# A change to a kernel

A Trainium2 kernel in Tile for eight cores. Each change is traced through the code before it is run; then its result is given, and at the end why.

## The inputs

From the reference program:

~~~python
D_MODEL = 1024
BATCH = 1
SEQ = 1024
DEPTH = 1
MIX_WIDTH = D_MODEL
D_CONV = MIX_WIDTH // 2
D_SSM = MIX_WIDTH - D_CONV
CONV_HEAD_DIM = 64
CONV_HEADS = D_CONV // CONV_HEAD_DIM
CONV_WIDTH = 3
SSM_GROUP_CH = 16
SSM_GROUPS = D_SSM // SSM_GROUP_CH
SSM_STATE = 64
D_FF = 256 * ((8 * D_MODEL // 3 + 255) // 256)
N_MOD = 9
EPS = 1e-6
DT_MIN = 1e-3
DT_MAX = 1e-1
kernel_name = "hymba_conv_s5_macaron_adaln_layer"
~~~

The reference program's inputs, by name, type and shape, before any split over the cores:

~~~text
x: bfloat16 [1, 1024, 1024]
cond: bfloat16 [1, 1024]
w_mod: bfloat16 [1, 1024, 9216]
b_mod: bfloat16 [1, 9216]
ffn1_norm: bfloat16 [1, 1024]
ffn1_w_gate: bfloat16 [1, 1024, 2816]
ffn1_w_up: bfloat16 [1, 1024, 2816]
ffn1_w_down: bfloat16 [1, 2816, 1024]
mix_norm: bfloat16 [1, 1024]
w_in: bfloat16 [1, 1024, 2048]
conv_w: bfloat16 [1, 3, 512]
lambda_re: bfloat16 [1, 32, 64]
lambda_im: bfloat16 [1, 32, 64]
log_dt: bfloat16 [1, 32]
ssm_b_re: bfloat16 [1, 32, 64, 16]
ssm_b_im: bfloat16 [1, 32, 64, 16]
ssm_c_re: bfloat16 [1, 32, 16, 64]
ssm_c_im: bfloat16 [1, 32, 16, 64]
ssm_d: bfloat16 [1, 512]
glu_w: bfloat16 [1, 512, 512]
glu_b: bfloat16 [1, 512]
out_norm_conv: bfloat16 [1, 512]
out_norm_ssm: bfloat16 [1, 512]
w_out: bfloat16 [1, 1024, 1024]
ffn2_norm: bfloat16 [1, 1024]
ffn2_w_gate: bfloat16 [1, 1024, 2816]
ffn2_w_up: bfloat16 [1, 1024, 2816]
ffn2_w_down: bfloat16 [1, 2816, 1024]
final_norm: bfloat16 [1024]
~~~

## The kernel

This version passes the check below. Parts that the changes do not touch are left out, as marked.

~~~python
import math
from concourse import masks, mybir
import concourse.bass as bass
CORES = ("core_a", "core_b", "hbm")
G = [list(range(8))]
# ... lines 6 to 11 stand in the diff
        "cond": (None, c),
        "w_mod": (None, c, None),
# ... lines 14 to 19 left out
        "conv_w": (None, None, c),
# ... lines 21 to 29 left out
def kernel(tc, ins, outs):
    nc = tc.nc
    bf = mybir.dt.bfloat16
    f32 = mybir.dt.float32
    AF = mybir.ActivationFunctionType
# ... lines 35 to 55 stand in the diff
        P.memset(vrb[:], 0.0)
# ... lines 57 to 65 stand in the diff
        cond = ct("cond", [128, 1])
        for g in range(2):
            S.dma_start(
                out=ldt[64 * g : 64 * g + 64, :],
                in_=ins["log_dt"][0].rearrange("(t g) -> g t", g=2)[g].unsqueeze(0).to_broadcast([64, 2]),
# ... lines 71 to 76 stand in the diff
        wu.append(ct("wu1", [128, 8, 352]))
        for l in (1, 2):
# ... lines 79 to 98 stand in the diff
        wout = ct("wout", [128, 8, 1024])
        gluw = ct("gluw", [128, 9, 512])
        def gate(dst, src):
            V.tensor_copy(dst, src)
        def load_small(q):
            if q == 0:
# ... lines 105 to 148 stand in the diff
        def load_ffn2(q, src):
            if not wg[1:]:
                w2 = wk1.tile([128, 2, 8, 352], bf, name="late")
                wg.append(w2[:, 0])
                wu.append(w2[:, 1])
            if q == 2:
                gate(wd[1][0:1, 0, 0:1], src)
                gate(wd[1][0:1, 2, 0:1], src)
                load_dn(1)
            else:
                gate((wg, wu)[q][1][0:1, 0, 0:1], src)
                load_gu(1, q)
# ... lines 161 to 168 left out
        P.memset(gluw[64:128, 8, :], 0.0)
        eps1 = ct("eps1", [128, 1], f32)
        V.memset(eps1[:], EPS)
# ... lines 172 to 180 stand in the diff
                out=y.bitcast(i32), in0=ms.bitcast(i32), scalar1=-0.5, scalar2=float(0x5F1FFFF9), op0=mul, op1=add
            )
            for c0, c1 in ((1.68191391, -0.703952253), (1.5, -0.5)):
                if pool:
                    P.tensor_tensor(out=t, in0=y, in1=y, op=mul)
                    P.tensor_tensor(out=t, in0=t, in1=ms, op=mul)
                    P.tensor_scalar(out=t, in0=t, scalar1=c1, scalar2=c0, op0=mul, op1=add)
                    P.tensor_tensor(out=y, in0=t, in1=y, op=mul)
                else:
                    V.scalar_tensor_tensor(out=t, in0=y, scalar=c1, in1=y, op0=mul, op1=mul)
# ... lines 191 to 198 stand in the diff
        rs1 = [ct(f"rs1_{c}", [128, 8, 8, 32]) for c in range(NCH)]
        hb2a = ct("hb2a", [128, NCH, 2048])
        hb2 = [hb2a[:, c, :].rearrange("p (r k t) -> p r k t", r=8, k=8) for c in range(NCH)]
# ... lines 202 to 204 left out
        ym = [ct(f"ym_{c}", [128, 8, 32]) for c in range(NCH)]
        md = [ct(f"md{i}", [128, n], f32) for i, n in enumerate((16, 24, 32))]
        mr = [ct(f"mr{i}", [128, 8, n], f32) for i, n in enumerate((16, 24, 32))]
        bufs = [*hb1, *rs1, hb2a, fina, *ym, *mr]
# ... lines 209 to 217 stand in the diff
        INw = ct("INw", [128, 2, 2, 2, 128])
        CP = ct("CP", [128, 2, 2, 5, 64])
        Tm = ct("Tm", [128, 256])
        cosT = ct("cosT", [128, 2, 64], f32)
        sinT = ct("sinT", [128, 2, 64], f32)
        RL = ct("RL", [128, 2, 64], f32)
        car = ct("car", [128, 2, 2], f32)
        Sst = ct("Sst", [128, 2, 2, 65])
        st = es.enter_context(tc.sbuf_pool(name="sset", bufs=1))
        z = ct("z", [64, 1026])
        dcv = ct("dcv", [64, 3, 64])
        def s(name, shape, dt=f32):
            return st.tile(shape, dt, name=name)
        jn = s("jn", [128, NJ])
        WB = s("WB", [128, 2, 2, 4, 64], bf)
        def ssm_consts():
# ... lines 234 to 241 left out
            P.memset(CP[:], 0.0)
            V.memset(Tm[64:128, 0:64], 0.0)
        def ssm_setup():
            re, im = lre[:], lim[:]
            dt = s("dt", [128, 2])
            S.activation(out=dt[:], in_=ldt[:], func=AF.Exp)
# ... lines 248 to 250 left out
            S.activation(out=th[:], in_=a[:], func=AF.Tanh, scale=0.5)
            aj = s("aj", [128, 2, 9])
            for t in range(2):
# ... lines 254 to 260 stand in the diff
            wr = s("wr", [128, 2])
# ... lines 262 to 269 left out
            P.tensor_tensor(out=ang[:], in0=ang[:], in1=rnd[:], op=sub)
# ... lines 271 to 281 stand in the diff
            em = s("em", [128, 2])
# ... lines 283 to 286 left out
            P.tensor_tensor(out=nr[:], in0=em[:], in1=sc[:, 1, :, 1], op=mul)
            hs = s("hs", [128, 2])
# ... lines 289 to 295 stand in the diff
            P.tensor_tensor(out=tmp[:], in0=im, in1=im, op=mul)
# ... lines 297 to 303 left out
            P.tensor_tensor(out=tmp[:], in0=nr[:], in1=im, op=mul)
# ... lines 305 to 316 stand in the diff
            W4 = s("W4", [128, 2, 2, 4, 16])
            sh = [128, 4, 16]
            for t in range(2):
                cmul(
                    [W4[:, 0, t], W4[:, 1, t]],
                    Pw[:, 0, t, 5:9].unsqueeze(2).to_broadcast(sh),
                    Pw[:, 1, t, 5:9].unsqueeze(2).to_broadcast(sh),
                    Bb[:, 0, t].unsqueeze(1).to_broadcast(sh),
# ... lines 325 to 331 stand in the diff
                T.transpose(pc[:], Cc[:, i].rearrange("p d c -> p (d c)"), ident[0:64, 0:64])
# ... lines 333 to 339 stand in the diff
                cmul(
                    [CL[:, 0, t], CL[:, 1, t]],
                    Pw[:, 0, t, 0:5].unsqueeze(2).to_broadcast(sh5),
                    Pw[:, 1, t, 0:5].unsqueeze(2).to_broadcast(sh5),
                    Ct[:, 0, t].unsqueeze(1).to_broadcast(sh5),
# ... lines 345 to 359 stand in the diff
                    for i in range(2):
                        T.transpose(
                            pw[:, t, i, :],
                            WB[:, t, i, 2 * half : 2 * half + 2, :].rearrange("p n c -> p (n c)"),
# ... lines 364 to 370 stand in the diff
                for i in range(2):
                    T.matmul(
                        pk[:],
                        WB[:, t, i, 2:4, :].rearrange("p n c -> p (n c)"),
                        CP[:, t, i, 0:3, :].rearrange("p n c -> p (n c)"),
                        start=(n == 0),
# ... lines 377 to 383 stand in the diff
            S.activation(out=k1[64:128], in_=pk[64:128, 0:64], func=AF.Copy)
# ... lines 385 to 389 left out
            )
# ... lines 391 to 398 stand in the diff
        V.tensor_copy(c2[:, 0:1], cact[:])
        V.tensor_tensor(out=c2[:, 1:2], in0=cact[:], in1=c2[:, 0:1], op=sub)
        mod = ct("mod", [128, 72], f32)
        vc = ct("vc", [128, 128], f32)
        MR = ((0, 16), (16, 24), (40, 32))
        def modpart(i):
            lo, n = MR[i]
            pm = psm.tile([128, 32, 2], f32, name="sm")
            w = (wm0[:], wm1[:, 0:3072], wm1[:, 3072:7168])[i]
            for j in range(n):
                T.matmul(pm[:, j, :], w[:, 128 * j : 128 * j + 128], c2[:], start=True, stop=True)
            V.tensor_reduce(out=md[i][:], in_=pm[:, 0:n, :], axis=AX.X, op=add)
            send(mr[i][:], md[i][:], repeat="R p j -> S p R j")
        def modsum(i):
            lo, n = MR[i]
            V.tensor_reduce(out=mod[:, lo : lo + n], in_=mr[i][:].rearrange("p r j -> p j r"), axis=AX.X, op=add)
            V.tensor_tensor(out=mod[:, lo : lo + n], in0=mod[:, lo : lo + n], in1=vc[:, lo : lo + n], op=add)
        sq0 = wk1.tile([128, 1024], bf, name="red4")
        sq1 = wk1.tile([128, 1024], bf, name="sq1")
        ss0 = ct("ss0", [128, 2], f32)
        S.activation(out=sq0[:], in_=x0[:, 0, :], func=AF.Square, accum_out=ss0[:, 0:1])
# ... lines 420 to 423 left out
        V.tensor_scalar(out=ss0[:], in0=ss0[:], scalar1=1.0 / 1024, scalar2=EPS, op0=mul, op1=add)
        rs0 = rsqrt(ss0[:], 128, 2)
        V.tensor_scalar(out=x0[:, 1, :], in0=x0[:, 1, :], scalar1=rs0[:, 1:2], scalar2=None, op0=mul)
        V.tensor_scalar(out=x0[:, 0, :], in0=x0[:, 0, :], scalar1=rs0[:, 0:1], scalar2=None, op0=mul)
        pv = psm.tile([128, 80], bf, name="sm")
# ... lines 429 to 440 left out
        V.scalar_tensor_tensor(out=A1[:], in0=mod[:, 8:16], scalar=1.0, in1=vc[:, 72:80], op0=add, op1=mul)
        hc0 = hb1[0][:].rearrange("p r k t -> p (r k t)").rearrange("p (k t) -> p k t", k=8)
        for k in (0, 4, 1, 5, 2, 6, 3, 7):
            src = p0[k // 4][:, k % 4, :]
            if k < 4:
                S.activation(out=hc0[:, k, :], in_=src, func=AF.Identity, scale=A1[:, k : k + 1], bias=mod[:, k : k + 1])
            else:
                V.tensor_scalar(out=hc0[:, k, :], in0=src, scalar1=A1[:, k : k + 1], scalar2=mod[:, k : k + 1], op0=mul, op1=add)
        xsa = ct("xsa", [128, NCH, 8, 32], f32)
        xs = [xsa[:, c] for c in range(NCH)]
        def own():
            xsq = wk1.tile([128, 1024], bf, name="red4")
            ssum = ct("ssum", [128, 1], f32)
            S.activation(out=xsq[:], in_=xo[:], func=AF.Square, accum_out=ssum[:])
            V.tensor_scalar(out=ssum[:], in0=ssum[:], scalar1=1.0 / 1024, scalar2=EPS, op0=mul, op1=add)
# ... lines 456 to 462 stand in the diff
            h1 = wk.tile([128, 3, 8, 32], bf, name="snd")
            for k in range(8):
                src = pn[:, k, 32:128].rearrange("p (c t) -> p c t", c=3)
# ... lines 466 to 472 stand in the diff
            S.activation(
                out=xsa[:].rearrange("p c k t -> p k c t"), in_=px[:].rearrange("p k (c t) -> p k c t", c=NCH), func=AF.Copy
            )
        def vec_rest():
            pv = psm.tile([128, 48], bf, name="sm")
            T.transpose(pv[:], vrb[:], ident[0:48, 0:48])
            V.tensor_copy(vc[:, 80:128], pv[:])
        G1, A2, A3, G3 = [ct(n, [128, 8], f32) for n in ("G1", "A2", "A3", "G3")]
        Bh = ct("Bh", [128, 2, 8, 2])
        bmix = ct("bmix", [128, 2], f32)
# ... lines 483 to 489 stand in the diff
            V.tensor_copy(Bh[:, 0, :, 0], mod[:, 24:32])
# ... lines 491 to 497 stand in the diff
            V.tensor_copy(Bh[:, 1, :, 0], mod[:, 48:56])
            V.tensor_tensor(out=Bh[:, 1, :, 1], in0=mod[:, 48:56], in1=Bh[:, 1, :, 0], op=sub)
        def bias_mix():
            pb = psm.tile([128, 2, 2], f32, name="sm")
            for j in range(2):
                for k in range(8):
                    T.matmul(
                        pb[:, j, :],
                        win[:, k, 2 * j : 2 * j + 2, :].rearrange("p a b -> p (a b)"),
                        Bh[:, 0, k, :],
                        start=(k == 0),
                        stop=(k == 7),
                    )
            V.tensor_reduce(out=bmix[:], in_=pb[:], axis=AX.X, op=add)
        def bias_ffn2(q):
            w = (wg, wu)[q][1]
            pb = psm.tile([128, 3, 2], f32, name="sm")
            for f in range(3):
                for k in range(8):
                    T.matmul(
                        pb[: FS[f], f, :], w[:, k, 128 * f : 128 * f + FS[f]], Bh[:, 1, k, :], start=(k == 0), stop=(k == 7)
                    )
            V.tensor_reduce(out=bff[:, q, 0:2], in_=pb[:, 0:2, :], axis=AX.X, op=add)
            V.tensor_reduce(out=bff[0:96, q, 2:3], in_=pb[0:96, 2:3, :], axis=AX.X, op=add)
        snd = {}
        act = {}
        def ffn_gu(l, c, f):
            fs = FS[f]
            if f == 0:
                act[l, c] = wk.tile([128, 3, 256], bf, name="act")
            ps = pmm.tile([128, 2, 256], f32, name="mm")
            for j, w in enumerate((wg[l], wu[l])):
                for k in range(8):
                    if (l, c) == (0, 0):
                        o, rhs = ps[:fs, j, :], hc0[:, k, :]
                    else:
                        o, rhs = ps[:fs, j, :].rearrange("p (r t) -> p r t", r=8), (hb1, hb3)[l][c][:, :, k, :]
                    T.matmul(o, w[:, k, 128 * f : 128 * f + fs], rhs, start=(k == 0), stop=(k == 7))
            sg = wk.tile([128, 256], bf, name="sg")
            a = act[l, c][:fs, f, :]
            if l:
                S.activation(out=sg[:fs], in_=ps[:fs, 0, :], func=AF.Silu, bias=bff[:fs, 0, f : f + 1])
                V.scalar_tensor_tensor(out=a, in0=ps[:fs, 1, :], scalar=bff[:fs, 1, f : f + 1], in1=sg[:fs], op0=add, op1=mul)
            else:
                S.activation(out=sg[:fs], in_=ps[:fs, 0, :], func=AF.Silu)
                V.tensor_tensor(out=a, in0=sg[:fs], in1=ps[:fs, 1, :], op=mul)
        def ffn_dn(l, c, q):
            if q == 0:
                snd[l, c] = wk.tile([128, 8, 8, 32], bf, name="snd")
            ps = pdn.tile([128, 2, 256], f32, name="dn")
            for j in range(2):
                kd = 2 * q + j
                for f in range(3):
                    fs = FS[f]
                    T.matmul(
                        ps[:, j, :],
                        wd[l][:fs, f, 128 * kd : 128 * kd + 128],
                        act[l, c][:fs, f, :],
                        start=(f == 0),
                        stop=(f == 2),
                    )
            if (l, c) == (0, 0):
                S.activation(
                    out=snd[l, c][:, :, 2 * q : 2 * q + 2, :].rearrange("p s k t -> p k s t"),
                    in_=ps[:].rearrange("p k (s t) -> p k s t", s=8),
                    func=AF.Copy,
                )
# ... lines 565 to 576 stand in the diff
            return col.unsqueeze(2).to_broadcast([128, 8, n])
        def add_partials(rc, Gt, x):
            a = wk1.tile([128, 4, 256], bf, name="red4")
            v = rc.rearrange("p r k t -> p r (k t)")
            V.tensor_tensor(out=a[:], in0=v[:, 0:4], in1=v[:, 4:8], op=add)
            b = wk1.tile([128, 2, 256], bf, name="red2")
            V.tensor_tensor(out=b[:], in0=a[:, 0:2], in1=a[:, 2:4], op=add)
            d = wk1.tile([128, 8, 32], f32, name="red1")
            V.tensor_tensor(out=d[:].rearrange("p k t -> p (k t)"), in0=b[:, 0], in1=b[:, 1], op=add)
            if Gt is not None:
                V.tensor_tensor(out=d[:], in0=d[:], in1=bc(Gt), op=mul)
            V.tensor_tensor(out=x, in0=x, in1=d[:], op=add)
        def square(x):
            sq = wk.tile([128, 8, 32], bf, name="sq")
            S.activation(out=sq[:], in_=x, func=AF.Square)
            return sq
        def norm_send(x, sq, A, dst, pool):
            xa = wk.tile([128, 8, 32], f32, name="xa")
            P.tensor_tensor(out=xa[:], in0=x, in1=bc(A), op=mul)
# ... lines 596 to 609 stand in the diff
            x = xs[c]
            add_partials(rs2[c][:], None, x)
# ... lines 612 to 625 stand in the diff
                out=fo[sl, 512:1024], in0=pt[1][:].rearrange("p k d -> p (k d)"), scalar1=rr, scalar2=None, op0=mul
# ... lines 627 to 635 stand in the diff
                for k in range(8):
                    T.matmul(
                        ps[:, j, :].rearrange("p (r t) -> p r t", r=8),
                        win[:, k, 2 * j : 2 * j + 2, :].rearrange("p a b -> p (a b)"),
# ... lines 640 to 643 left out
            u2 = wk.tile([128, 2, 64], bf, name="u2")
            uv = ps[64:128, 1, :].rearrange("p (j m e) -> p e m j", m=2, e=2)
            for e in range(2):
                S.activation(out=u2[64 * e : 64 * e + 64], in_=uv[:, e], func=AF.Identity, bias=bmix[64:128, 1:2])
            cg = wk1.tile([64, 256], f32, name="cg")
            S.activation(out=cg[:], in_=ps[64:128, 0, :], func=AF.Identity, bias=bmix[64:128, 0:1])
            bg = wk1.tile([64, 256], f32, name="bg")
# ... lines 651 to 662 stand in the diff
            cb = cosT[:].unsqueeze(1).to_broadcast([128, 2, 2, 64])
            sb = sinT[:].unsqueeze(1).to_broadcast([128, 2, 2, 64])
            V.tensor_tensor(out=pc[:], in0=pi[:], in1=cb, op=mul)
            V.tensor_tensor(out=qs[:], in0=pi[:], in1=sb, op=mul)
            V.tensor_tensor(out=rot[:, 0], in0=pc[:, 0], in1=qs[:, 1], op=add)
            V.tensor_tensor(out=rot[:, 1], in0=pc[:, 1], in1=qs[:, 0], op=sub)
            sc_ = wk1.tile([128, 2, 2, 64], f32, name="scn")
            for i in range(2):
                for t in range(2):
                    V.tensor_tensor_scan(
                        out=sc_[:, i, t, :], data0=RL[:, t, :], data1=rot[:, i, t, :], initial=car[:, i, t : t + 1], op0=mul, op1=add
                    )
            V.tensor_tensor(out=pc[:], in0=sc_[:], in1=cb, op=mul)
            V.tensor_tensor(out=qs[:], in0=sc_[:], in1=sb, op=mul)
            if c:
                V.tensor_copy(Sst[:, :, :, 0:1], car[:].unsqueeze(3))
            V.tensor_tensor(out=Sst[:, 0, :, 1:65], in0=pc[:, 0], in1=qs[:, 1], op=sub)
# ... lines 680 to 696 stand in the diff
            for m in range(2):
                for t in range(2):
                    for i in range(2):
                        T.matmul(
                            py[:, m, :],
                            CP[:, t, i, 2 * m + 1 : 2 * m + 3, :].rearrange("p n c -> p (n c)"),
# ... lines 703 to 706 left out
            y2 = wk1.tile([128, 128], f32, name="y2")
            S.activation(out=y2[:], in_=py[:].rearrange("p m j -> p (m j)"), func=AF.Square)
            yy = wk1.tile([128, 128], f32, name="yy")
# ... lines 710 to 720 left out
        def mix_out(c):
            y = ym[c]
            pg = psm.tile([128, 4, 32], f32, name="sm")
            for m in range(4):
                T.matmul(pg[:, m, :], gluw[64:128, 8, 128 * m : 128 * m + 128], ones2[64:128, :], start=True, stop=False)
                for r_ in range(8):
                    T.matmul(
                        pg[:, m, :],
                        gluw[64:128, r_, 128 * m : 128 * m + 128],
# ... lines 730 to 733 left out
            sg = wk1.tile([128, 4, 2, 32], f32, name="sgl")
            for e in range(2):
                S.activation(out=sg[64:128, :, e, :], in_=pg[64 * e : 64 * e + 64], func=AF.Tanh, scale=0.25)
            yv = y[64:128].rearrange("p r t -> p (r t)")
            V.scalar_tensor_tensor(
                out=yv, in0=sg[64:128].rearrange("p m e t -> p (m e t)"), scalar=1.0, in1=yv, op0=add, op1=mul
            )
# ... lines 741 to 756 stand in the diff
                    T.matmul(po[:, kd, :], wout[:, r_, 128 * kd : 128 * kd + 128], yn[:, r_, :], start=(r_ == 0), stop=(r_ == 7))
            t = wk1.tile([128, 8, 32], f32, name="t32")
# ... lines 759 to 846 stand in the diff
~~~

## The check

Each version is built for the chip and then run in the instruction-level simulator with its race detector on. The run must end, and the outputs must be finite and agree with the reference within bounds. A version can fail by a data race, a semaphore race, a deadlock, NaN or inf, wrong values, a read of memory that it has not written, or a refusal by the build. The simulator fills memory that was never written with NaN and refuses most reads of bytes that still belong to an earlier tile. Tile gives a tile its slot at its first write; tiles of one tag take their slots in the order in which the code first writes them, while other ready work may be reordered; a deadlock over slots is found when the kernel is built.

## Change 1, to the kernel above

~~~diff
--- before.py
+++ after.py
@@ -6,6 +6,41 @@
 NCH = 4
 FS = (128, 128, 96)
 EPS = 1e-6
+ORDER = None
+SLOT = {}
+BUFS = {
+    "ps": (1, 512, 8),
+    "snd": (0, 2048, 2),
+    "sg": (0, 256, 3),
+    "act": (0, 768, 3),
+    "rq_y": (1, 32, 4),
+    "rq_t": (1, 32, 4),
+    "ms": (1, 32, 4),
+    "sq": (0, 256, 3),
+    "xa": (1, 256, 2),
+    "hsnd": (0, 256, 2),
+    "xg": (0, 256, 2),
+    "u2": (0, 128, 2),
+    "yc": (0, 256, 2),
+    "red4": (0, 1024, 2),
+    "red2": (0, 512, 2),
+    "red1": (1, 256, 2),
+    "sq1": (0, 1024, 1),
+    "late": (0, 7168, 1),
+    "cg": (1, 256, 2),
+    "bg": (1, 256, 2),
+    "pc": (1, 256, 2),
+    "qs": (1, 256, 2),
+    "rot": (1, 256, 2),
+    "scn": (1, 256, 2),
+    "y2": (1, 128, 2),
+    "yy": (1, 128, 2),
+    "sgl": (1, 256, 2),
+    "yg": (1, 256, 2),
+    "yn": (0, 256, 2),
+    "t32": (1, 256, 2),
+    "cm_u": (1, 80, 2),
+}
 def input_shard_spec():
     c = CORES
     return {
@@ -35,21 +70,61 @@
     OP = mybir.AluOpType
     AX = mybir.AxisListType
     mul, add, sub = OP.mult, OP.add, OP.subtract
-    V, S, P, T = nc.vector, nc.scalar, nc.gpsimd, nc.tensor
+    atoms = []
+    direct = [True]
+    class Rec:
+        def __init__(self, eng, key):
+            self.eng, self.key = eng, key
+        def __getattr__(self, m):
+            fn = getattr(self.eng, m)
+            def call(*a, **k):
+                if direct[0]:
+                    return fn(*a, **k)
+                if self.key == "T" and atoms and atoms[-1][0] == "T" and len(atoms[-1]) < 9:
+                    atoms[-1].append(lambda: fn(*a, **k))
+                else:
+                    atoms.append([self.key, lambda: fn(*a, **k)])
+            return call
+    V, S, P, T, D = [Rec(e, k) for e, k in zip((nc.vector, nc.scalar, nc.gpsimd, nc.tensor, nc.sync), "VSPTD")]
+    def cut():
+        if atoms:
+            atoms.append(["-"])
     out = outs[0]
     from contextlib import ExitStack
     es = ExitStack()
     with es:
         cst = es.enter_context(tc.sbuf_pool(name="cst", bufs=1))
-        wk = es.enter_context(tc.sbuf_pool(name="wk", bufs=2))
-        wk1 = es.enter_context(tc.sbuf_pool(name="wk1", bufs=1))
-        pmm = es.enter_context(tc.psum_pool(name="pmm", bufs=3))
-        pdn = es.enter_context(tc.psum_pool(name="pdn", bufs=2))
-        psm = es.enter_context(tc.psum_pool(name="psm", bufs=3))
+        psp = es.enter_context(tc.psum_pool(name="psp", bufs=1))
         i32 = mybir.dt.int32
         def ct(name, shape, dt=bf):
             return cst.tile(shape, dt, name=name)
         es.enter_context(tc.manual_schedule())
+        class Slots:
+            def __init__(self, psum):
+                self.psum, self.base, self.n = psum, {}, {}
+            def tile(self, shape, dt, name):
+                tag = "ps" if self.psum else name
+                kind, size, bufs = BUFS[tag]
+                if tag not in self.base:
+                    pool = psp if self.psum else cst
+                    self.base[tag] = [pool.tile([128, size], (bf, f32)[kind], name=f"{tag}{i}") for i in range(bufs)]
+                    self.n[tag] = 0
+                i = self.n[tag]
+                self.n[tag] += 1
+                b = self.base[tag][SLOT[tag][i] if tag in SLOT else i % bufs]
+                n = 1
+                for d in shape[1:]:
+                    n *= d
+                v = b[:]
+                if kind and dt == bf:
+                    v = v.bitcast(bf)
+                v = v[0 : shape[0], 0:n]
+                if len(shape) > 2:
+                    ax = "abcde"[: len(shape) - 1]
+                    v = v.rearrange(f"p ({' '.join(ax)}) -> p {' '.join(ax)}", **dict(zip(ax, shape[1:])))
+                return v
+        wk = wk1 = Slots(False)
+        pmm = pdn = psm = Slots(True)
         ident = ct("ident", [128, 128])
         masks.make_identity(nc, ident[:])
         vrb = ct("vrb", [48, 128])
@@ -57,9 +132,9 @@
         x0 = wk.tile([128, 2, 1024], bf, name="snd")
         wm0 = ct("wm0", [128, 2048])
         wm1 = wk1.tile([128, 7168], bf, name="late")
-        nc.sync.dma_start(out=x0[:, 0, :], in_=ins["x"][0][0:128, :])
-        nc.sync.dma_start(out=wm0[:], in_=ins["w_mod"][0][:, 0:2048])
-        nc.sync.dma_start(out=x0[:, 1, :], in_=ins["x"][0][128:256, :])
+        D.dma_start(out=x0[:, 0, :], in_=ins["x"][0][0:128, :])
+        D.dma_start(out=wm0[:], in_=ins["w_mod"][0][:, 0:2048])
+        D.dma_start(out=x0[:, 1, :], in_=ins["x"][0][128:256, :])
         ldt = ct("ldt", [128, 2])
         lre = ct("lre", [128, 2])
         lim = ct("lim", [128, 2])
@@ -71,6 +146,7 @@
             )
         S.dma_start(out=lre[:], in_=ins["lambda_re"][0].rearrange("(t g) p -> (g p) t", t=2))
         S.dma_start(out=cond[:], in_=ins["cond"].rearrange("a p -> p a"))
+        S.dma_start(out=lim[:], in_=ins["lambda_im"][0].rearrange("(t g) p -> (g p) t", t=2))
         vra = ct("vra", [80, 128])
         wg, wu, wd = [], [], []
         wg.append(ct("wg1", [128, 8, 352]))
@@ -79,20 +155,20 @@
             wd.append(ct(f"wd{l}", [128, 3, 1024]))
         def load_gu(l, q):
             nm = ("gate", "up")[q]
-            nc.sync.dma_start(out=(wg, wu)[q][l][:, :, :], in_=ins[f"ffn{l+1}_w_{nm}"][0].rearrange("(k p) f -> p k f", p=128))
+            D.dma_start(out=(wg, wu)[q][l][:, :, :], in_=ins[f"ffn{l+1}_w_{nm}"][0].rearrange("(k p) f -> p k f", p=128))
         def load_dn(l):
             d = ins[f"ffn{l+1}_w_down"][0]
-            nc.sync.dma_start(out=wd[l][:, 0:2, :], in_=d[0:256, :].rearrange("(f p) d -> p f d", p=128))
-            nc.sync.dma_start(out=wd[l][0:96, 2, :], in_=d[256:352, :])
+            D.dma_start(out=wd[l][:, 0:2, :], in_=d[0:256, :].rearrange("(f p) d -> p f d", p=128))
+            D.dma_start(out=wd[l][0:96, 2, :], in_=d[256:352, :])
         load_gu(0, 0)
-        nc.sync.dma_start(out=vra[0:72, :], in_=ins["b_mod"][0].rearrange("(m p) -> m p", p=128))
+        D.dma_start(out=vra[0:72, :], in_=ins["b_mod"][0].rearrange("(m p) -> m p", p=128))
         pid = nc.sync.partition_id()
         xo = ct("xo", [128, 1024])
         x4 = ins["x"][0].rearrange("(c s t) d -> s c t d", c=NCH, s=8)
         for c in range(NCH):
-            nc.sync.dma_start(out=xo[32 * c : 32 * c + 32, :], in_=x4[bass.ds(pid, 1), c].squeeze(0))
+            D.dma_start(out=xo[32 * c : 32 * c + 32, :], in_=x4[bass.ds(pid, 1), c].squeeze(0))
         load_gu(0, 1)
-        nc.sync.dma_start(out=vra[72:80, :], in_=ins["ffn1_norm"][0].rearrange("(m p) -> m p", p=128))
+        D.dma_start(out=vra[72:80, :], in_=ins["ffn1_norm"][0].rearrange("(m p) -> m p", p=128))
         Bc = ct("Bc", [128, 2, 2, 16])
         Cc = ct("Cc", [64, 2, 2, 64])
         win = ct("win", [128, 8, 4, 64])
@@ -105,44 +181,43 @@
                 r = 0
                 for nm in ("mix_norm", "ffn2_norm", "final_norm"):
                     src = ins[nm] if nm == "final_norm" else ins[nm][0]
-                    nc.sync.dma_start(out=vrb[r : r + 8, :], in_=src.rearrange("(m p) -> m p", p=128))
+                    D.dma_start(out=vrb[r : r + 8, :], in_=src.rearrange("(m p) -> m p", p=128))
                     r += 8
-                nc.sync.dma_start(out=vrb[24:32, 0:64], in_=ins["out_norm_conv"][0].rearrange("(m p) -> m p", p=64))
-                nc.sync.dma_start(out=vrb[24:32, 64:128], in_=ins["out_norm_ssm"][0].rearrange("(m p) -> m p", p=64))
-                nc.sync.dma_start(
+                D.dma_start(out=vrb[24:32, 0:64], in_=ins["out_norm_conv"][0].rearrange("(m p) -> m p", p=64))
+                D.dma_start(out=vrb[24:32, 64:128], in_=ins["out_norm_ssm"][0].rearrange("(m p) -> m p", p=64))
+                D.dma_start(
                     out=vrb[32:33, :].rearrange("a (t c) -> a t c", t=2),
                     in_=ins["ssm_d"][:].unsqueeze(1).to_broadcast([1, 2, 64]),
                 )
-                nc.sync.dma_start(out=vrb[33:36, 0:64], in_=ins["conv_w"][0])
+                D.dma_start(out=vrb[33:36, 0:64], in_=ins["conv_w"][0])
             else:
                 for i, nm in enumerate(("re", "im")):
-                    nc.sync.dma_start(out=Bc[:, i], in_=ins[f"ssm_b_{nm}"][0].rearrange("(t g) p c -> (g p) t c", t=2))
-                    nc.sync.dma_start(
+                    D.dma_start(out=Bc[:, i], in_=ins[f"ssm_b_{nm}"][0].rearrange("(t g) p c -> (g p) t c", t=2))
+                    D.dma_start(
                         out=Cc[:, i],
                         in_=ins[f"ssm_c_{nm}"][0].rearrange("g c p -> (g c) p").unsqueeze(1).to_broadcast([64, 2, 64]),
                     )
         load_dn(0)
         load_small(0)
-        nc.sync.dma_start(out=lim[:], in_=ins["lambda_im"][0].rearrange("(t g) p -> (g p) t", t=2))
         def load_wmod(q, src):
             lo = (2048, 3584, 5120, 7168, 9216)[q]
             hi = (2048, 3584, 5120, 7168, 9216)[q + 1]
             if src is not None:
                 gate(wm1[0:1, lo - 2048 : lo - 2047], src)
-            nc.sync.dma_start(out=wm1[:, lo - 2048 : hi - 2048], in_=ins["w_mod"][0][:, lo:hi])
+            D.dma_start(out=wm1[:, lo - 2048 : hi - 2048], in_=ins["w_mod"][0][:, lo:hi])
         w5 = ins["w_in"][0].rearrange("(k p) (t s j) -> s t p k j", p=128, t=4, s=8)
         def load_win(t, src):
             gate(win[0:1, 0, t, 0:1], src)
-            nc.sync.dma_start(out=win[:, :, t, :], in_=w5[bass.ds(pid, 1), t].squeeze(0))
+            D.dma_start(out=win[:, :, t, :], in_=w5[bass.ds(pid, 1), t].squeeze(0))
         def load_glu(src):
             gate(gluw[64:65, 0, 0:1], src)
-            nc.sync.dma_start(out=gluw[64:128, 0:8, :], in_=ins["glu_w"][0].rearrange("(r p) d -> p r d", p=64))
-            nc.sync.dma_start(out=gluw[64:65, 8, :], in_=ins["glu_b"][:])
+            D.dma_start(out=gluw[64:128, 0:8, :], in_=ins["glu_w"][0].rearrange("(r p) d -> p r d", p=64))
+            D.dma_start(out=gluw[64:65, 8, :], in_=ins["glu_b"][:])
         def load_wout(h, src):
             wo = ins["w_out"][0]
             b, q = h % 2, h // 2
             gate(wout[64 * b : 64 * b + 1, 4 * q, 0:1], src)
-            nc.sync.dma_start(
+            D.dma_start(
                 out=wout[64 * b : 64 * b + 64, 4 * q : 4 * q + 4, :],
                 in_=wo[512 * b + 256 * q : 512 * b + 256 * q + 256].rearrange("(r p) d -> p r d", p=64),
             )
@@ -172,9 +247,9 @@
         epsv = ct("epsv", [128, 1], f32)
         V.memset(epsv[0:64], EPS)
         V.memset(epsv[64:128], 16.0 * EPS)
-        def rsqrt(ms, p, n, pool=False):
+        def rsq(ms, p, n, pool=False):
             y = wk.tile([128, 32], f32, name="rq_y")
-            t = wk1.tile([128, 32], f32, name="rq_t")
+            t = wk.tile([128, 32], f32, name="rq_t")
             y, t = y[0:p, 0:n], t[0:p, 0:n]
             E = P if pool else V
             E.tensor_scalar(
@@ -191,8 +266,9 @@
                     V.tensor_tensor(out=t, in0=t, in1=ms, op=mul)
                     V.scalar_tensor_tensor(out=y, in0=t, scalar=c0, in1=y, op0=add, op1=mul)
             return y
+        rsqrt = rsq
         def mean_eps(ps, p, n):
-            ms = wk1.tile([128, 32], f32, name="ms")
+            ms = wk.tile([128, 32], f32, name="ms")
             S.activation(out=ms[0:p, 0:n], in_=ps, func=AF.Identity, scale=1.0 / 1024, bias=eps1[0:p, :])
             return ms[0:p, 0:n]
         hb1 = [ct(f"hb1_{c}", [128, 8, 8, 32]) for c in range(NCH)]
@@ -209,9 +285,11 @@
         cc = es.enter_context(tc.collective(replica_groups=G, shared_outs=[b[:] for b in bufs], sems=31))
         slots = iter(cc.sems)
         def send(dst, src, **kw):
-            sem = next(slots)
-            inc = cc.remote_dma_broadcast_einops(dst, src, remote_sem=sem, **kw)
-            cc.wait_inc(sem, inc, acquire=[dst])
+            def go():
+                sem = next(slots)
+                inc = cc.remote_dma_broadcast_einops(dst, src, remote_sem=sem, **kw)
+                cc.wait_inc(sem, inc, acquire=[dst])
+            atoms.append(["P", go])
         NJ = 74
         TW = 2.0 * math.pi
         MAGIC = 12582912.0
@@ -254,7 +332,6 @@
                 V.tensor_scalar(out=aj[:, t], in0=jn[:, 0:9], scalar1=a[:, t : t + 1], scalar2=None, op0=mul)
             rk = s("rk", [128, 2, 9])
             S.activation(out=rk[:], in_=aj[:], func=AF.Exp)
-            yield
             w = s("w", [128, 2])
             P.tensor_tensor(out=w[:], in0=im, in1=dt[:], op=mul)
             P.tensor_scalar(out=w[:], in0=w[:], scalar1=1.0 / TW, scalar2=None, op0=mul)
@@ -271,11 +348,10 @@
             P.tensor_scalar(out=ang[:], in0=ang[:], scalar1=0.4999999, scalar2=-0.4999999, op0=OP.min, op1=OP.max)
             sc = s("sc", [128, 2, 2, NJ])
             S.activation(out=sc[:], in_=ang[:], func=AF.Sin, scale=TW)
-            yield
-            P.tensor_copy(sinT[:], sc[:, 0, :, 10:74])
-            P.tensor_copy(cosT[:], sc[:, 1, :, 10:74])
+            V.tensor_copy(sinT[:], sc[:, 0, :, 10:74])
+            V.tensor_copy(cosT[:], sc[:, 1, :, 10:74])
             for t in range(2):
-                P.tensor_copy(RL[:, t], rk[:, t, 4:5].to_broadcast([128, 64]))
+                V.tensor_copy(RL[:, t], rk[:, t, 4:5].to_broadcast([128, 64]))
             Pw = s("Pw", [128, 2, 2, 9])
             P.tensor_tensor(out=Pw[:, 0], in0=rk[:], in1=sc[:, 1, :, 0:9], op=mul)
             P.tensor_tensor(out=Pw[:, 1], in0=rk[:], in1=sc[:, 0, :, 0:9], op=mul)
@@ -289,7 +365,6 @@
             P.tensor_tensor(out=hs[:], in0=sc[:, 0, :, 9], in1=sc[:, 0, :, 9], op=mul)
             V.scalar_tensor_tensor(out=nr[:], in0=hs[:], scalar=-2.0, in1=nr[:], op0=mul, op1=add)
             ni = Pw[:, 1, :, 1]
-            yield
             m2 = s("m2", [128, 2])
             tmp = s("tmp", [128, 2])
             P.tensor_tensor(out=m2[:], in0=re, in1=re, op=mul)
@@ -305,12 +380,11 @@
             P.tensor_tensor(out=q[:, 1], in0=q[:, 1], in1=tmp[:], op=sub)
             P.tensor_tensor(out=q[:], in0=q[:], in1=m2[:].unsqueeze(1).to_broadcast([128, 2, 2]), op=mul)
             def cmul(o, xr, xi, yr, yi, shape):
-                u = s("cm_u", shape)
+                u = wk.tile(shape, f32, name="cm_u")
                 for oo, p0, p1, p2, p3, f in ((o[0], xr, yr, xi, yi, sub), (o[1], xr, yi, xi, yr, add)):
                     P.tensor_tensor(out=oo, in0=p0, in1=p1, op=mul)
                     P.tensor_tensor(out=u[:], in0=p2, in1=p3, op=mul)
                     P.tensor_tensor(out=oo, in0=oo, in1=u[:], op=f)
-            yield
             Bb = s("Bb", [128, 2, 2, 16])
             qb = [q[:, i].unsqueeze(2).to_broadcast([128, 2, 16]) for i in range(2)]
             cmul([Bb[:, 0], Bb[:, 1]], qb[0], qb[1], Bc[:, 0], Bc[:, 1], [128, 2, 16])
@@ -325,7 +399,6 @@
                     Bb[:, 1, t].unsqueeze(1).to_broadcast(sh),
                     sh,
                 )
-            yield
             Ct = s("Ct", [128, 2, 2, 16])
             for i in range(2):
                 pc = psm.tile([128, 64], bf, name="sm")
@@ -333,7 +406,6 @@
                 pcv = pc[:].rearrange("p (t g c) -> p t g c", t=2, g=2)
                 for g in range(2):
                     V.tensor_copy(Ct[64 * g : 64 * g + 64, i], pcv[64 * g : 64 * g + 64, :, g, :])
-            yield
             CL = s("CL", [128, 2, 2, 5, 16])
             sh5 = [128, 5, 16]
             for t in range(2):
@@ -345,15 +417,13 @@
                     Ct[:, 1, t].unsqueeze(1).to_broadcast(sh5),
                     sh5,
                 )
-            yield
             for i in range(2):
                 for t in range(2):
                     for g in range(2):
                         pp = slice(64 * g, 64 * g + 64)
                         cs = slice(16 * (2 * t + g), 16 * (2 * t + g) + 16)
-                        P.tensor_copy(WB[pp, t, i, :, cs], W4[pp, i, t])
-                        P.tensor_scalar(out=CP[pp, t, i, :, cs], in0=CL[pp, i, t], scalar1=(1.0, -1.0)[i], scalar2=None, op0=mul)
-            yield
+                        V.tensor_copy(WB[pp, t, i, :, cs], W4[pp, i, t])
+                        V.tensor_scalar(out=CP[pp, t, i, :, cs], in0=CL[pp, i, t], scalar1=(1.0, -1.0)[i], scalar2=None, op0=mul)
             for half in range(2):
                 pw = psm.tile([128, 2, 2, 128], bf, name="sm")
                 for t in range(2):
@@ -364,7 +434,6 @@
                             ident[:],
                         )
                 S.activation(out=INw[:, half], in_=pw[:], func=AF.Copy)
-            yield
             pk = psm.tile([128, 192], f32, name="sm")
             n = 0
             for t in range(2):
@@ -377,7 +446,6 @@
                         stop=(n == 3),
                     )
                     n += 1
-            yield
             k0 = s("k0", [64, 64])
             S.activation(out=k0[:], in_=pk[64:128, 0:64], func=AF.Copy)
             k1 = s("k1", [128, 64])
@@ -391,8 +459,10 @@
             for w in range(3):
                 P.tensor_scalar(out=dcv[:, w, :], in0=ident[0:64, 0:64], scalar1=vc[0:64, 113 + w : 114 + w], scalar2=None, op0=mul)
         ssm_consts()
-        su_gen = ssm_setup()
-        next(su_gen)
+        load_small(1)
+        load_wmod(0, None)
+        load_wmod(1, None)
+        direct[0] = False
         cact = ct("cact", [128, 1], f32)
         S.activation(out=cact[:], in_=cond[:], func=AF.Silu)
         c2 = ct("c2", [128, 2])
@@ -456,7 +526,6 @@
             rst0 = rsqrt(ssum[:], 128, 1)
             xn = wk1.tile([128, 1024], bf, name="sq1")
             V.tensor_scalar(out=xn[:], in0=xo[:], scalar1=rst0, scalar2=None, op0=mul)
-            yield
             pn = psm.tile([128, 8, 128], bf, name="sm")
             for k in range(8):
                 T.transpose(pn[:, k, :], xn[:, 128 * k : 128 * k + 128], ident[:])
@@ -466,7 +535,6 @@
                 V.tensor_scalar(out=h1[:, :, k, :], in0=src, scalar1=A1[:, k : k + 1], scalar2=mod[:, k : k + 1], op0=mul, op1=add)
             for c in range(1, NCH):
                 send(hb1[c][:], h1[:, c - 1], repeat="R p k t -> S p R k t")
-            yield
             px = psm.tile([128, 8, 128], bf, name="sm")
             for k in range(8):
                 T.transpose(px[:, k, :], xo[:, 128 * k : 128 * k + 128], ident[:])
@@ -483,7 +551,6 @@
         bff = ct("bff", [128, 2, 3], f32)
         def mods2():
             modpart(1)
-            yield
             modsum(1)
             V.tensor_scalar(out=G1[:], in0=mod[:, 16:24], scalar1=0.5, scalar2=None, op0=mul)
             V.scalar_tensor_tensor(out=A2[:], in0=mod[:, 32:40], scalar=1.0, in1=vc[:, 80:88], op0=add, op1=mul)
@@ -491,7 +558,6 @@
             V.tensor_tensor(out=Bh[:, 0, :, 1], in0=mod[:, 24:32], in1=Bh[:, 0, :, 0], op=sub)
         def mods3():
             modpart(2)
-            yield
             modsum(2)
             V.scalar_tensor_tensor(out=A3[:], in0=mod[:, 56:64], scalar=1.0, in1=vc[:, 88:96], op0=add, op1=mul)
             V.tensor_scalar(out=G3[:], in0=mod[:, 64:72], scalar1=0.5, scalar2=None, op0=mul)
@@ -565,12 +631,11 @@
                 return
             for j in range(2):
                 kd = 2 * q + j
-                S.activation(
-                    out=snd[l, c][:, :, kd, :],
-                    in_=ps[:, j, :].rearrange("p (s t) -> p s t", s=8),
-                    func=AF.Copy,
-                    scale=(G1, G3)[l][:, kd : kd + 1],
-                )
+                o, i, gn = snd[l, c][:, :, kd, :], ps[:, j, :].rearrange("p (s t) -> p s t", s=8), (G1, G3)[l][:, kd : kd + 1]
+                if q == 1:
+                    V.tensor_scalar(out=o, in0=i, scalar1=gn, scalar2=None, op0=mul)
+                else:
+                    S.activation(out=o, in_=i, func=AF.Copy, scale=gn)
         def rs_send(l, c):
             send((rs1, rs2)[l][c][:], snd[l, c][:], rearrange="R p S k t -> S p R k t")
         def bc(col, n=32):
@@ -596,14 +661,13 @@
             pst = psm.tile([128, 32], f32, name="sm")
             for k in range(8):
                 T.matmul(pst[:], ones[:], sq[:, k, :], start=(k == 0), stop=(k == 7))
-            rr = rsqrt(mean_eps(pst[:], 128, 32), 128, 32, pool)
+            rr = rsq(mean_eps(pst[:], 128, 32), 128, 32, pool)
             h = wk.tile([128, 8, 32], bf, name="hsnd")
             V.tensor_tensor(out=h[:], in0=xa[:], in1=rr.unsqueeze(1).to_broadcast([128, 8, 32]), op=mul)
             send(dst, h[:], repeat="R p k t -> S p R k t")
         def post1(c):
             add_partials(rs1[c][:], None if c else G1[:], xs[c])
             sq = square(xs[c])
-            yield
             norm_send(xs[c], sq, A2[:], hb2[c], True)
         fo = xo
         def post2(c):
@@ -612,14 +676,13 @@
             sq = square(x)
             xg = wk.tile([128, 8, 32], bf, name="xg")
             (V if c == 3 else P).tensor_tensor(out=xg[:], in0=x, in1=bc(vc[:, 96:104]), op=mul)
-            yield
             pst = psm.tile([32, 1], f32, name="sm")
             for k in range(8):
                 T.matmul(pst[:], sq[:, k, :], ones[:, 0:1], start=(k == 0), stop=(k == 7))
             pt = [psm.tile([32, 4, 128], bf, name="sm") for _ in range(2)]
             for k in range(8):
                 T.transpose(pt[k // 4][:, k % 4, :], xg[:, k, :], ident[:])
-            rr = rsqrt(mean_eps(pst[:], 32, 1), 32, 1, c < 3)
+            rr = rsq(mean_eps(pst[:], 32, 1), 32, 1, c < 3)
             sl = slice(32 * c, 32 * c + 32)
             S.activation(out=fo[sl, 0:512], in_=pt[0][:].rearrange("p k d -> p (k d)"), func=AF.Copy, scale=rr)
             V.tensor_scalar(
@@ -627,9 +690,8 @@
             )
             fin = fina[sl]
             send(fin, fo[sl, :], repeat="R p d -> S p R d")
-            yield
             ov = out[0, 256 * c : 256 * c + 256, :].rearrange("(r t) d -> t r d", r=8)
-            nc.sync.dma_start(out=ov, in_=fin)
+            D.dma_start(out=ov, in_=fin)
         def mix_in(c):
             ps = pmm.tile([128, 2, 256], f32, name="mm")
             for j in (1, 0):
@@ -651,12 +713,21 @@
             S.activation(out=bg[:], in_=ps[0:64, 0, :], func=AF.Identity, bias=bmix[0:64, 0:1])
             o = 2 + 256 * c
             V.scalar_tensor_tensor(out=z[:, o : o + 256], in0=ps[0:64, 1, :], scalar=bmix[0:64, 1:2], in1=cg[:], op0=add, op1=mul)
-            yield
             pi = psm.tile([128, 2, 2, 64], f32, name="sm")
             for t in range(2):
                 for i in range(2):
                     for m in range(2):
                         T.matmul(pi[:, i, t, :], INw[:, m, t, i, :], u2[:, m, :], start=(m == 0), stop=(m == 1))
+            pz = psm.tile([64, 256], f32, name="sm")
+            for w in range(3):
+                T.matmul(pz[:], dcv[:, w, :], z[:, o - 2 + w : o + 254 + w], start=(w == 0), stop=(w == 2))
+            yc = wk.tile([128, 8, 32], bf, name="yc")
+            V.tensor_tensor(
+                out=yc[0:64],
+                in0=pz[:].rearrange("p (s t) -> p s t", s=8),
+                in1=bg[:].rearrange("p (s t) -> p s t", s=8),
+                op=mul,
+            )
             pc = wk1.tile([128, 2, 2, 64], f32, name="pc")
             qs = wk1.tile([128, 2, 2, 64], f32, name="qs")
             rot = wk1.tile([128, 2, 2, 64], f32, name="rot")
@@ -680,17 +751,6 @@
             V.tensor_tensor(out=Sst[:, 1, :, 1:65], in0=pc[:, 1], in1=qs[:, 0], op=add)
             V.tensor_tensor(out=car[:, 0, :], in0=pc[:, 0, :, 63], in1=qs[:, 1, :, 63], op=sub)
             V.tensor_tensor(out=car[:, 1, :], in0=pc[:, 1, :, 63], in1=qs[:, 0, :, 63], op=add)
-            pz = psm.tile([64, 256], f32, name="sm")
-            for w in range(3):
-                T.matmul(pz[:], dcv[:, w, :], z[:, o - 2 + w : o + 254 + w], start=(w == 0), stop=(w == 2))
-            yc = wk.tile([128, 8, 32], bf, name="yc")
-            V.tensor_tensor(
-                out=yc[0:64],
-                in0=pz[:].rearrange("p (s t) -> p s t", s=8),
-                in1=bg[:].rearrange("p (s t) -> p s t", s=8),
-                op=mul,
-            )
-            yield
             py = psm.tile([128, 2, 64], f32, name="sm")
             T.matmul(py[:], Tm[:, 0:128], u2[:], start=True, stop=False)
             T.matmul(py[:, 1, :], Tm[:, 128:256], u2[:, 0, :], start=False, stop=False)
@@ -741,16 +801,14 @@
             sq = square(y[:])
             yg = wk1.tile([128, 8, 32], f32, name="yg")
             P.tensor_tensor(out=yg[:], in0=y[:], in1=bc(vc[:, 104:112]), op=mul)
-            yield
             pst = psm.tile([128, 32], f32, name="sm")
             for k in range(8):
                 T.matmul(pst[:], oblk[:], sq[:, k, :], start=(k == 0), stop=(k == 7))
-            ms = wk1.tile([128, 32], f32, name="ms")
+            ms = wk.tile([128, 32], f32, name="ms")
             V.tensor_scalar(out=ms[:], in0=pst[:], scalar1=1.0 / 512, scalar2=epsv[:], op0=mul, op1=add)
-            rr = rsqrt(ms[:], 128, 32)
+            rr = rsq(ms[:], 128, 32)
             yn = wk1.tile([128, 8, 32], bf, name="yn")
             V.tensor_tensor(out=yn[:], in0=yg[:], in1=rr.unsqueeze(1).to_broadcast([128, 8, 32]), op=mul)
-            yield
             po = psm.tile([128, 8, 32], f32, name="sm")
             for kd in range(8):
                 for r_ in range(8):
@@ -759,88 +817,54 @@
             V.tensor_tensor(out=t[:], in0=po[:], in1=bc(mod[:, 40:48]), op=mul)
             V.tensor_tensor(out=xs[c], in0=xs[c], in1=t[:], op=add)
             sq = square(xs[c])
-            yield
             norm_send(xs[c], sq, A3[:], hb3[c][:], False)
-        jobs = {}
-        def job(name):
-            fn, *args = name
-            if name not in jobs:
-                jobs[name] = {"own": own, "mods2": mods2, "mods3": mods3, "setup": lambda: su_gen, "post1": post1, "post2": post2,
-                              "mix_in": mix_in, "mix_out": mix_out}[fn](*args)
-            next(jobs[name], None)
-        def run(items):
-            for it in items:
-                if callable(it):
-                    it()
-                else:
-                    job(it)
-        def g(l, c, f):
-            return lambda: ffn_gu(l, c, f)
-        def d(l, c, q=None):
-            def fn():
-                for i in range(4) if q is None else (q,):
-                    ffn_dn(l, c, i)
-                    if i == 3:
-                        rs_send(l, c)
-            return fn
         def ga(l, c, f):
-            return lambda: act[l, c][0:1, f, 0:1]
+            return act[l, c][0:1, f, 0:1]
         def gs(l, c, q):
-            return lambda: snd[l, c][0:1, 0, 2 * q, 0:1]
-        def L(fn, q, src):
-            return lambda: fn(q, src())
-        own_, m2_, m3_, su = ("own",), ("mods2",), ("mods3",), ("setup",)
-        P1, P2, MI, MO = [[(n, c) for c in range(NCH)] for n in ("post1", "post2", "mix_in", "mix_out")]
-        load_wmod(0, None)
-        load_wmod(1, None)
-        load_small(1)
-        run(
-            [
-                g(0, 0, 0), own_, su,
-                g(0, 0, 1), L(load_wmod, 2, ga(0, 0, 0)),
-                g(0, 0, 2), own_, su,
-                m2_, vec_rest,
-                d(0, 0, 0), own_, L(load_wmod, 3, ga(0, 0, 1)),
-                d(0, 0, 1), su, L(load_win, 0, gs(0, 0, 0)), L(load_win, 1, gs(0, 0, 0)),
-                d(0, 0, 2), d(0, 0, 3), su, L(load_win, 2, gs(0, 0, 2)), L(load_win, 3, gs(0, 0, 2)),
-                g(0, 1, 0), m2_, su, L(load_wout, 0, ga(0, 1, 0)),
-                g(0, 1, 1), P1[0], su, L(load_wout, 1, ga(0, 1, 1)),
-                g(0, 1, 2), P1[0], m3_, L(load_wout, 2, ga(0, 1, 2)),
-                g(0, 2, 0), su, L(load_wout, 3, ga(0, 2, 0)),
-                d(0, 1, 0), d(0, 1, 1), su,
-                d(0, 1, 2), d(0, 1, 3), m3_, su,
-                bias_mix, MI[0], lambda: load_glu(gs(0, 1, 3)()), su,
-                g(0, 2, 1), P1[1], MI[0], L(load_ffn2, 0, ga(0, 2, 1)),
-                g(0, 2, 2), P1[1], L(load_ffn2, 1, ga(0, 2, 2)),
-                g(0, 3, 0), L(load_ffn2, 2, ga(0, 3, 0)),
-                d(0, 2, 0), MI[0],
-                d(0, 2, 1), d(0, 2, 2), d(0, 2, 3),
-                g(0, 3, 1), MI[1], P1[2],
-                MO[0],
-                g(0, 3, 2), MO[0], lambda: bias_ffn2(0), lambda: bias_ffn2(1),
-                d(0, 3, 0), MO[0], MI[1],
-                d(0, 3, 1), d(0, 3, 2), MO[0], P1[2],
-                d(0, 3, 3), MI[1],
-                g(1, 0, 0), MI[2],
-                g(1, 0, 1), MO[1], MI[2],
-                g(1, 0, 2), MO[1], P1[3],
-                d(1, 0, 0), d(1, 0, 1), MO[1],
-                d(1, 0, 2), d(1, 0, 3), MO[1], MI[2], P1[3],
-                MO[2],
-                g(1, 1, 0), MI[3], MO[2],
-                g(1, 1, 1), MI[3],
-                g(1, 1, 2), MO[2], MI[3],
-                d(1, 1, 0), P2[0], MO[2],
-                d(1, 1, 1), d(1, 1, 2), d(1, 1, 3), MO[3],
-                g(1, 2, 0), P2[0], MO[3],
-                g(1, 2, 1), P2[1],
-                g(1, 2, 2), MO[3], P2[1],
-                d(1, 2, 0), MO[3], P2[0],
-                d(1, 2, 1), d(1, 2, 2), d(1, 2, 3),
-                g(1, 3, 0), P2[2], P2[1],
-                g(1, 3, 1),
-                g(1, 3, 2), P2[2],
-                d(1, 3), P2[2],
-                P2[3], P2[3], P2[3],
-            ]
-        )
+            return snd[l, c][0:1, 0, 2 * q, 0:1]
+        LOADS = {
+            (0, 0, "g", 0): lambda: load_wmod(2, ga(0, 0, 0)),
+            (0, 0, "g", 1): lambda: load_wmod(3, ga(0, 0, 1)),
+            (0, 0, "d", 0): lambda: (load_win(0, gs(0, 0, 0)), load_win(1, gs(0, 0, 0))),
+            (0, 0, "d", 2): lambda: (load_win(2, gs(0, 0, 2)), load_win(3, gs(0, 0, 2))),
+            (0, 1, "g", 0): lambda: load_wout(0, ga(0, 1, 0)),
+            (0, 1, "g", 1): lambda: load_wout(1, ga(0, 1, 1)),
+            (0, 1, "g", 2): lambda: load_wout(2, ga(0, 1, 2)),
+            (0, 1, "d", 0): lambda: load_wout(3, gs(0, 1, 0)),
+            (0, 1, "d", 3): lambda: load_glu(gs(0, 1, 3)),
+            (0, 2, "g", 1): lambda: load_ffn2(0, ga(0, 2, 1)),
+            (0, 2, "g", 2): lambda: load_ffn2(1, ga(0, 2, 2)),
+            (0, 2, "d", 1): lambda: load_ffn2(2, gs(0, 2, 1)),
+        }
+        def F(l, c):
+            for kind, n in (("g", 3), ("d", 4)):
+                for i in range(n):
+                    (ffn_gu if kind == "g" else ffn_dn)(l, c, i)
+                    if (l, c, kind, i) in LOADS:
+                        LOADS[l, c, kind, i]()
+            rs_send(l, c)
+        own()
+        vec_rest()
+        ssm_setup()
+        F(0, 0)
+        mods2()
+        post1(0)
+        F(0, 1)
+        bias_mix()
+        mods3()
+        post1(1)
+        for c in (2, 3):
+            F(0, c)
+            post1(c)
+        bias_ffn2(0)
+        bias_ffn2(1)
+        for c in range(NCH):
+            mix_in(c)
+            mix_out(c)
+        for c in range(NCH):
+            F(1, c)
+            post2(c)
+        order = ORDER or range(len(atoms))
+        for i in order:
+            for fn in atoms[i][1:]:
+                fn()
~~~

### Trace

1. The diff in order.
 - `BUFS`: sizes and counts for slot tags; `SLOT`: an optional slot per allocation of a tag; `ORDER`: the replay order.
 - `Rec` wraps V, S, P, T and a new D (sync); with `direct[0]` false, calls go into `atoms`.
 - Pools wk, wk1, pmm, pdn, psm become `Slots`, round-robin over fixed tiles in `cst` and in `psp` (8 tiles of 512 fp32).
 - The `lim` load moves from the sync queue to the scalar queue; other sync loads go through D.
 - `rq_t` and `ms` get 4 slots, and `rsqrt` is an alias of `rsq`.
 - `send` becomes one recorded atom.
 - All `yield` lines go.
 - sinT, cosT, RL, WB and CP writes move from P to V; `cm_u` moves to a slot tag.
 - `ffn_dn` evacuates q == 1 on V, except for (l, c) == (0, 0).
 - In `mix_in`, the pz/yc block moves ahead of the scan.
 - The job list becomes a straight sequence with `LOADS`, then the replay of `atoms`.

2. Do the recorded closures bind the right arguments? `__getattr__` binds a fresh `fn` at each attribute access and `call` makes fresh `a, k` per call, and each lambda closes over these. T atoms hold the key and up to 8 lambdas (`len(atoms[-1]) < 9`). With `ORDER = None`, `order` is `range(len(atoms))`, so replay order equals code order. The `["-"]` atom of `cut` would be empty, and `cut` is never called. Closed.

3. Does anything run in the wrong phase? Input loads, `ssm_consts()`, `load_small(1)` and `load_wmod(0/1, None)` run while `direct` is true. Everything from `cact` on is recorded. `send` always records, and its first call comes after `direct[0] = False`. `partition_id()` runs directly, before any use of `pid`. `next(slots)` runs at replay, in code order, so semaphores are handed out one per send. Visible sends: mr 3, hb1 3, rs1/rs2 8, hb2 4, hb3 4, fin 4, which is 26. A ym send per chunk would make 30 of 31, but its lines are left out and unchanged.

4. Does a generator remain that now silently does nothing? Old `ssm_setup` was advanced once by `next(su_gen)` and 10 times by `su`, so 10 yields finished it. The diff removes 10: after rk, sc, ni, cmul, W4, Ct, CL, WB/CP, INw, pk. `own` loses 2 (3 steps), `mods2`/`mods3` 1 each, `post1` 1, `post2` 2, `mix_in` 2, `mix_out` 3. Each matches the old step count, so all are plain functions.

5. Slot shapes. `snd` 2048 holds x0 [2,1024] and [8,8,32]; h1 is 768. `late` 7168 holds wm1 and w2 (2·8·352 = 5632). `red4` 1024 holds sq0, xsq and [4,256]. `cm_u` 80 covers 32, 64 and 5·16. sc_ and sgl are 256. PSUM: pn [8,128] bf16 is 1024 elements, which is 512 fp32 after `bitcast(bf)`; `ps` [2,256] is exactly 512. Eight banks are used, the same as 3+2+3 before. Every printed tag is in `BUFS`.

6. Does rotation overwrite a live slot? `snd`: x0 slot 0, h1 slot 1, F(0,0) slot 0, F(0,1) slot 1, then alternating; F(1,3) gets slot 1. x0 is read by transposes recorded before F(0,0), and each h1/snd is read by its own send before the second next allocation. `ps`: two p0 tiles are read by the hc0 loop straight after; `post2` holds three and `mix_in` four; `ffn_gu` holds one. None sees 8 further allocations. `act` with 3 slots serves one live (l, c). Where a fixed tile is reused, the earlier access is in that tile's history, so Tile orders it.

7. `late` is one tile used under two names. wm1 columns 3072:7168 are read by `modpart(2)` in `mods3()`, which precedes F(0,2). The w2 gates and loads come at (0,2,"g",1) for the first half, columns 0:2816, and at (0,2,"g",2) for the second, columns 2816:5632. The second half's write follows that read in replay order and overlaps its columns in the same tile, so a dependency exists. wm1 itself: columns 0:3072 come from direct loads q 0 and 1, the rest from LOADS in F(0,0), all before `mods2`/`mods3`.

8. Names read before they are written? `vec_rest` writes vc 80:128 before `ssm_setup` uses vc 113+. F(0,1) reads G1, set in `mods2()` just before. `post1(0)` reads G1 and A2, same place. `bias_mix` reads Bh[:,0] from `mods2` and win from F(0,0). `bias_ffn2` reads Bh[:,1] from `mods3` and `wg[1]`, appended in F(0,2). `mix_out` reads mod 40:48 from `modsum(2)`, which covers 40:72. F(1,c) reads G3, wd[1] and bff, all earlier. gluw is loaded at (0,1,"d",3) and wout in F(0,1), both before `mix_out`. Closed.

9. New operands on V. sinT/cosT/RL/WB/CP are SBUF to SBUF with matching partitions `pp`. `V.tensor_scalar(out=o, in0=i, scalar1=gn ...)` has one PSUM fp32 input, an fp32 [128,1] scalar and bf16 SBUF output. The Trainium skill's PSUM page allows VectorE one PSUM tensor input. S handles q 0, 2, 3 in other tiles, so no bank is shared without an edge.

10. In `mix_in`, pz reads z up to o+254+2, written just above; yc reads bg and pz. The scan does not touch these. With pc and qs on two slots, no alias appears.

11. Cross-core writes. The aliases on lines 202–204 are left out. The new order is more serial: F(0,·) ends before any `mix_in`, and F(1,·) starts after every `mix_out`. Every peer's rs2 or hb3 write still follows an all-to-all exchange. `wait_inc` on P sits after its own send, and all cores run the same order, so no cycle forms.

12. SBUF space. New slots: snd 8192, sg 1536, act 4608, rq/ms 1536, sq 1536, xa 2048, hsnd+xg 2048, u2+yc 1536, red4 4096, red2+red1 4096, sq1 2048, late 14336, the six 1 KiB tags 12288, y2/yy 2048, sgl+yg 4096, yn 1024, t32 2048, cm_u 640: 69760. Constants come to about 129700 (weights, hb1/rs1/hb2a 49152, xsa and so on). sset is about 12700, part of it left out. The sum is near 212200 against about 208 KiB = 212992 by the Trainium skill's SBUF page. It appears to fit with under 1 KiB to spare, but left-out tiles keep the total from being exact.

13. Forecast. Data flow, slot lifetimes, banks and semaphores close on the printed lines. The riskiest new access is w2 over wm1 in `late`, closed by `mods3()` preceding F(0,2) within one tile. The remaining doubt is a build refusal for space, which the printed lines do not establish. A pass is the likelier outcome.

Verdict before the run: it passes the check (chance of passing: 71 in 100).

### Result

The version was refused by the build.

~~~text
ValueError: Not enough space for pool "cst" with 211.4375 kb per partition, max_allocated=0 in MemoryType.SB. There was 207.8740234375 kb per partition left
Pool allocated at kernel.py:112
~~~

## Trying a fix

The build refuses pool "cst": 211.4375 KiB per partition requested, 207.8740234375 left, that is 216512 against 212863 bytes. `Slots.tile` takes every SBUF slot from `cst`, and the counts in `BUFS` add up to 69760 bytes, where `wk` at 2 and `wk1` at 1 took 50688. The other `cst` tiles thus take 146752, more than the 129700 of step 12. Clearing the printed overrun of 3649 bytes is not enough, since `sset` needs its own space after `cst`. Restoring the old counts removes 18752 bytes: 15168 from the doubled `wk1` tags and `cm_u`, 2560 from `sg`, `act` and `sq`, 1024 from `rq_y`, `rq_t` and `ms`. That leaves 51008, of which 320 is `cm_u`, moved out of `sset`. The counts are the fault, so recorder, slots and order stay.

~~~diff
--- before.py
+++ after.py
@@ -12,10 +12,10 @@
     "ps": (1, 512, 8),
     "snd": (0, 2048, 2),
-    "sg": (0, 256, 3),
-    "act": (0, 768, 3),
-    "rq_y": (1, 32, 4),
-    "rq_t": (1, 32, 4),
-    "ms": (1, 32, 4),
-    "sq": (0, 256, 3),
+    "sg": (0, 256, 2),
+    "act": (0, 768, 2),
+    "rq_y": (1, 32, 2),
+    "rq_t": (1, 32, 1),
+    "ms": (1, 32, 1),
+    "sq": (0, 256, 2),
     "xa": (1, 256, 2),
     "hsnd": (0, 256, 2),
@@ -23,22 +23,22 @@
     "u2": (0, 128, 2),
     "yc": (0, 256, 2),
-    "red4": (0, 1024, 2),
-    "red2": (0, 512, 2),
-    "red1": (1, 256, 2),
+    "red4": (0, 1024, 1),
+    "red2": (0, 512, 1),
+    "red1": (1, 256, 1),
     "sq1": (0, 1024, 1),
     "late": (0, 7168, 1),
-    "cg": (1, 256, 2),
-    "bg": (1, 256, 2),
-    "pc": (1, 256, 2),
-    "qs": (1, 256, 2),
-    "rot": (1, 256, 2),
-    "scn": (1, 256, 2),
-    "y2": (1, 128, 2),
-    "yy": (1, 128, 2),
-    "sgl": (1, 256, 2),
-    "yg": (1, 256, 2),
-    "yn": (0, 256, 2),
-    "t32": (1, 256, 2),
-    "cm_u": (1, 80, 2),
+    "cg": (1, 256, 1),
+    "bg": (1, 256, 1),
+    "pc": (1, 256, 1),
+    "qs": (1, 256, 1),
+    "rot": (1, 256, 1),
+    "scn": (1, 256, 1),
+    "y2": (1, 128, 1),
+    "yy": (1, 128, 1),
+    "sgl": (1, 256, 1),
+    "yg": (1, 256, 1),
+    "yn": (0, 256, 1),
+    "t32": (1, 256, 1),
+    "cm_u": (1, 80, 1),
 }
 def input_shard_spec():
~~~

The slots and `sset` together return to the total of the passing version, with `cst` at 197760 bytes and 15103 left for `sset`, so the space fault should close. Each tag cut to one slot is fully consumed in code order before its next allocation, and `act`, `sq`, `sg` and `rq_y` have at most one live value at a time. The remaining risk is a second fault hidden by the refusal, in left-out aliases or in replay of the recorded calls. Chance of passing: 76 in 100.

The patched version passed the check.

The pass confirms that the space fault is cured: fixed tiles are removed from `cst`, so the need itself shrinks. It does not show that every cut was needed, and no hunk was tested alone; the patched version was not run on a chip. It gives up all the added slots outside `ps`, and with them the reuse without waiting that they allowed. The recorder, the fixed slots and the order stay.

## Why change 1 failed

The deciding rule comes from the message: a pool must fit in what is left of a partition. Every tile of `cst` is held for the whole kernel, so each count in `BUFS` costs its full size. Before the change, `bufs=2` on `wk` and `bufs=1` on `wk1` held most of these tags, apart from `cm_u` in `sset`, to fewer tiles, and all the SBUF pools together fitted.

On a chip. The build refuses this version, so no program exists and nothing reaches a chip.

The trace in hindsight. Step 12 went wrong. Its slot sum, 69760, is right, but its constants are 17052 bytes too low. Most of that is probably `fina`, whose declaration is left out. `send(fin, fo[sl, :], repeat="R p d -> S p R d")` and the output view "(r t) d -> t r d" with r=8 point to eight rows of 1024 bf16 per partition, 16384 bytes; one row would be 2048, which is 14336 less. `z` and `dcv`, 2436 bytes, are declared after the `sset` pool is opened but are made by `ct`, so they lie in `cst`; the step may have counted them in its figure for `sset`.

The step also reached "under 1 KiB to spare" and let a sum that tight, resting on unseen tiles, count as fitting. Its limit of 212992 was 129 bytes high.

Step 11 gives `wait_inc` a place on P after the send; by default it executes nothing, and later accesses to the acquired buffers wait. Steps 2 to 10 found no second fault, and the patched version keeps the lines they traced apart from the slot counts.

To carry over. When rotating pools are replaced by a table of fixed slots, add up slot bytes times count, every constant in the pool and the other pools that share the memory, sizing a tile whose declaration is unseen from its sends and views (a gather destination carries the factor of eight); a sum that rests on estimated tiles and lands within 1 KiB of the limit does not show a fit.
